# A change to a kernel

A Trainium2 kernel in Tile. Each change is traced through the code before it is run; then its result is given, and at the end why.

## The inputs

From the reference program:

~~~python
D_MODEL = 1024
BATCH = 1
SEQ = 512
DEPTH = 2
N_MIXERS = 2
N_A_LAYERS = (DEPTH + 1) // 2
N_B_LAYERS = DEPTH // 2
DA_HEADS = 8
DA_HEAD_DIM = 64
DA_V_DIM = 2 * DA_HEAD_DIM
Q_BLOCK = 128
REL_BUCKETS = 32
REL_MAX_EXACT = REL_BUCKETS // 2
REL_MAX_DIST = 128
SGU_CHUNK = 128
SGU_WIDTH = D_MODEL
SGU_GROUPS = 8
SGU_GROUP_DIM = SGU_WIDTH // SGU_GROUPS
D_FF = 2816
N_MOD = 9
EPS = 1e-6
NEG_INF = -1e30
kernel_name = 'hybrid_diffattn_sgu_macaron'
_drawn_inputs = setup_inputs
def setup_inputs(seed: int = 0) -> dict:
    key = jax.random.key(seed)
    ks = jax.random.split(key, 32)
    D, F = D_MODEL, D_FF
    gain = lambda k, shape: 1.0 + _normal(k, shape, 0.1)
    return {
        'x': _normal(ks[0], (BATCH, SEQ, D), 1.0),
        'c': _normal(ks[1], (BATCH, D), 1.0),
        'rel_bias': _normal(ks[2], (REL_BUCKETS, DA_HEADS), 0.5),
        'ada_w': _normal(ks[3], (DEPTH, D, N_MOD * D), 0.5 * D ** -0.5),
        'ada_b': _normal(ks[4], (DEPTH, N_MOD * D), 0.02),
        'ln_ffn1': gain(ks[5], (DEPTH, D)),
        'ffn1_wg': _normal(ks[6], (DEPTH, D, F), D ** -0.5),
        'ffn1_wu': _normal(ks[7], (DEPTH, D, F), D ** -0.5),
        'ffn1_wd': _normal(ks[8], (DEPTH, F, D), F ** -0.5),
        'ln_mix': gain(ks[9], (DEPTH, D)),
        'ln_ffn2': gain(ks[10], (DEPTH, D)),
        'ffn2_wg': _normal(ks[11], (DEPTH, D, F), D ** -0.5),
        'ffn2_wu': _normal(ks[12], (DEPTH, D, F), D ** -0.5),
        'ffn2_wd': _normal(ks[13], (DEPTH, F, D), F ** -0.5),
        'ln_out': gain(ks[14], (DEPTH, D)),
        'attn_w_qkv': _normal(ks[15], (N_A_LAYERS, D, 3 * D), D ** -0.5),
        'attn_q_norm': gain(ks[16], (N_A_LAYERS, DA_HEAD_DIM)),
        'attn_k_norm': gain(ks[17], (N_A_LAYERS, DA_HEAD_DIM)),
        'attn_lq1': _normal(ks[18], (N_A_LAYERS, DA_HEAD_DIM), 0.1),
        'attn_lk1': _normal(ks[19], (N_A_LAYERS, DA_HEAD_DIM), 0.1),
        'attn_lq2': _normal(ks[20], (N_A_LAYERS, DA_HEAD_DIM), 0.1),
        'attn_lk2': _normal(ks[21], (N_A_LAYERS, DA_HEAD_DIM), 0.1),
        'attn_subln': gain(ks[22], (N_A_LAYERS, DA_V_DIM)),
        'attn_w_o': _normal(ks[23], (N_A_LAYERS, D, D), D ** -0.5),
        'sgu_w_in': _normal(ks[24], (N_B_LAYERS, D, 2 * SGU_WIDTH), D ** -0.5),
        'sgu_ln_g': gain(ks[25], (N_B_LAYERS, SGU_WIDTH)),
        'sgu_ln_b': _normal(ks[26], (N_B_LAYERS, SGU_WIDTH), 0.02),
        'sgu_w_s': _normal(ks[27], (N_B_LAYERS, SGU_GROUPS, SGU_CHUNK, SGU_CHUNK), SGU_CHUNK ** -0.5),
        'sgu_b_s': gain(ks[28], (N_B_LAYERS, SGU_GROUPS, SGU_CHUNK)),
        'sgu_w_out': _normal(ks[29], (N_B_LAYERS, SGU_WIDTH, D), SGU_WIDTH ** -0.5),
    }
def setup_inputs(seed=0):
    import zlib
    import numpy as np
    out = dict(_drawn_inputs(seed))
    spreads = {}
    factors = {'ln_ffn2': 2.696,
     'attn_q_norm': 4.105,
     'attn_k_norm': 4.92,
     'attn_lq2': 8.0,
     'attn_lk2': 6.542,
     'attn_subln': 2.725,
     'sgu_ln_g': 3.618,
     'sgu_ln_b': 8.0}
    for name, (base, spread) in spreads.items():
        noise = np.random.default_rng([zlib.crc32(name.encode()), seed]).standard_normal(out[name].shape)
        drawn = base * np.exp(spread * noise) if base else spread * noise
        out[name] = __import__('jax').numpy.asarray(drawn.astype(out[name].dtype))
    for name, factor in factors.items():
        out[name] = (out[name] * factor).astype(out[name].dtype)
    return out
~~~

## The kernel

This version passes the check below. Parts that the changes do not touch are left out, as marked.

~~~python
import math
from contextlib import ExitStack
import numpy as np
import concourse.bass as bass
import concourse.tile as tile
from concourse import mybir
from concourse.masks import make_identity, make_lower_triangular
from concourse._compat import with_exitstack
F32 = mybir.dt.float32
F32R = mybir.dt.float32r
U32 = mybir.dt.uint32
I32 = mybir.dt.int32
AF = mybir.ActivationFunctionType
ALU = mybir.AluOpType
AX = mybir.AxisListType
P = 128
S = 512
D = 1024
KT = D // P
FF = 2816
FT = FF // P
H = 8
HD = 64
NB = S // P
EPS = 1e-6
NEG = -1e30
BUCKETS = 32
MAX_EXACT = 16
MAX_DIST = 128
NCOL = 640
def _bucket_runs():
# ... lines 32 to 38 left out
    for y in range(1, S + 1):
        if y == S or b[y] != b[lo]:
            runs.append((lo, y, int(b[lo])))
            lo = y
    return runs
class InOrder:
    def __init__(self, tc, eng):
        self.tc, self.eng, self.on = tc, eng, False
    def __getattr__(self, name):
        f = getattr(self.eng, name)
        def call(*a, **kw):
            r = f(*a, **kw)
            return self.tc.keep_in_program_order(r) if self.on else r
        return call
@with_exitstack
def macaron_kernel(ctx: ExitStack, tc: tile.TileContext, T: dict, out: bass.AP):
    nc = tc.nc
    V, A, PE, G, SY = (InOrder(tc, e) for e in (nc.vector, nc.scalar, nc.tensor, nc.gpsimd, nc.sync))
    def in_order(on, *engines):
        for e in engines:
            e.on = on
    cst = ctx.enter_context(tc.tile_pool(name="cst", bufs=1))
    tiny = ctx.enter_context(tc.tile_pool(name="tiny", bufs=4))
    hxp = ctx.enter_context(tc.tile_pool(name="hxp", bufs=1))
    wrp = ctx.enter_context(tc.tile_pool(name="wrp", bufs=4))
    whp = ctx.enter_context(tc.tile_pool(name="whp", bufs=5))
    apool = ctx.enter_context(tc.tile_pool(name="apool", bufs=24))
    npool = ctx.enter_context(tc.tile_pool(name="npool", bufs=2))
    accp = ctx.enter_context(tc.tile_pool(name="accp", bufs=1))
    psm = ctx.enter_context(tc.tile_pool(name="psm", bufs=6, space=bass.MemoryType.PSUM))
    pss = ctx.enter_context(tc.tile_pool(name="pss", bufs=2, space=bass.MemoryType.PSUM))
    dram = ctx.enter_context(tc.tile_pool(name="dram", bufs=1, space=bass.MemoryType.DRAM))
    uid = [0]
    def nm(s):
        uid[0] += 1
        return f"{s}_{uid[0]}"
    def mm_bank():
        return psm.tile([P, 512], F32, tag="mm", name=nm("mm"))
    def sm_bank():
        return pss.tile([P, 512], F32, tag="sm", name=nm("sm"))
    def a_tile(dt=F32):
        return apool.tile([P, S], dt, tag="a", name=nm("a"))
    def tt(out, a, b, op):
        V.tensor_tensor(out=out, in0=a, in1=b, op=op)
    def ts(out, a, s1, op0, s2=None, op1=None):
        if op1 is None:
            V.tensor_scalar(out=out, in0=a, scalar1=s1, scalar2=None, op0=op0)
        else:
            V.tensor_scalar(out=out, in0=a, scalar1=s1, scalar2=s2, op0=op0, op1=op1)
    def stt(out, a, s, b, op0, op1):
        V.scalar_tensor_tensor(out=out, in0=a, scalar=s, in1=b, op0=op0, op1=op1)
    def rsqrt(v, n):
        if n <= 4:
            y = tiny.tile([P, 32], F32, tag="rq_y", name=nm("rq_y"))
            G.tensor_tensor(out=y[:, :n], in0=v, in1=mhalf[:, :n], op=ALU.pow)
            return y[:, :n]
        i = tiny.tile([P, 32], U32, tag="rq_i", name=nm("rq_i"), bufs=2)
        j = tiny.tile([P, 32], I32, tag="rq_j", name=nm("rq_j"), bufs=2)
# ... lines 97 to 99 left out
        for it in range(3):
            t = tiny.tile([P, 32], F32, tag="rq_t", name=nm("rq_t"), bufs=2)
            tt(t[:, :n], y, y, ALU.mult)
            u = tiny.tile([P, 32], F32, tag="rq_u", name=nm("rq_u"), bufs=2)
            stt(u[:, :n], t[:, :n], -0.5, v, ALU.mult, ALU.mult)
            z = tiny.tile([P, 32], F32, tag="rq_y", name=nm("rq_y"))
# ... lines 106 to 108 left out
    ident = cst.tile([P, P], F32, name="ident")
    make_identity(nc, ident)
    mhalf = cst.tile([P, 32], F32, name="mhalf")
    V.memset(mhalf, -0.5)
    ones = cst.tile([P, 1], F32, name="ones")
    V.memset(ones, 1.0)
    warm = tiny.tile([P, 1], F32, tag="warm", name="warm")
    A.activation(warm, ones, AF.Silu)
    ones_f = a_tile()[:, :P]
    V.memset(ones_f, 1.0)
    ones_r = cst.tile([P, P], F32R, name="ones_r")
    V.tensor_copy(out=ones_r, in_=ones_f)
    x = [hxp.tile([P, S], F32, name=f"x{d}") for d in range(KT)]
    h_hi = [hxp.tile([P, S], F32R, name=f"hh{d}") for d in range(KT)]
    h_lo = [hxp.tile([P, S], F32R, name=f"hl{d}") for d in range(KT)]
    ada_w, ada_b = T["ada_w"], T["ada_b"]
    plan = []
    def add_w(key, parts, k, n):
        plan.append(dict(key=key, parts=parts, k=k, n=n, kind="w"))
    def wsrc(w, r0, k, c0, n):
        return w[r0 : r0 + k * P, c0 : c0 + n].rearrange("(k p) c -> p k c", p=P)
    class Stream:
        def __init__(self):
            self.nload = 0
            self.ahead = 1
            self.nconv = 0
            self.done = {}
            self.raw = {}
        def load(self, i):
            it = plan[i]
            if it["kind"] == "s":
                for name, src in it["parts"]:
                    r = raw_block(name)
                    SY.dma_start(out=r.rearrange("p (k c) -> p k c", k=4), in_=src)
                    it["raw"][name] = r
                return
            r = wrp.tile([P, 1024], F32, tag="wr", name=nm("wr"))
            k, n = it["k"], it["n"]
            v = r[:, : k * n].rearrange("p (k c) -> p k c", k=k)
            for off, cnt, src in it["parts"]:
                SY.dma_start(out=v[:, :, off : off + cnt], in_=src)
            self.raw[i] = r
        def conv(self, i):
            it = plan[i]
            if it["kind"] == "s":
                self.done[it["key"]] = sum_block(it)
                return
            r = self.raw.pop(i)
            k, n = it["k"], it["n"]
            if it["kind"] == "ada":
                ada_step(it["key"], r)
                return
            tot = k * n
            hi = whp.tile([P, 1024], F32R, tag="wh", name=nm("wh"))
            lo = whp.tile([P, 1024], F32R, tag="wl", name=nm("wl"))
            A.copy(out=hi[:, :tot], in_=r[:, :tot])
            tt(lo[:, :tot], r[:, :tot], hi[:, :tot].bitcast(F32), ALU.subtract)
            self.done[it["key"]] = tuple(
                z[:, :tot].rearrange("p (k c) -> p k c", k=k) for z in (hi, lo)
            )
        def get(self, key):
            pos = next(i for i, it in enumerate(plan) if it["key"] == key)
            while self.nload < min(len(plan), pos + 1 + self.ahead):
                self.load(self.nload)
                self.nload += 1
            while self.nconv < min(len(plan), self.nload, pos + 2):
                self.conv(self.nconv)
                self.nconv += 1
            flush_late()
            return self.done.pop(key)
    st = Stream()
    BLOCKS = ("A", "C+D", "C+D-A", "B", "A-C", "B+A-C-D", "D")
    fast_pool = [None]
    def raw_block(name):
        if name in "AB":
            return wrp.tile([P, 1024], F32, tag="wr", name=nm("wr"))
        return fast_pool[0].tile([P, 1024], F32, tag="wq", name=nm("wq"), bufs=3)
    def sum_block(it):
        raw, name = it["raw"], it["name"]
        if name == "C+D":
            raw["S"] = fast_pool[0].tile([P, 1024], F32, tag="ws", name=nm("ws"), bufs=1)
            tt(raw["S"], raw["C"], raw["D"], ALU.add)
            r = raw["S"]
        elif name == "C+D-A":
            r = raw["S"]
            tt(r, r, raw["A"], ALU.subtract)
        elif name == "A-C":
            r = raw["A"]
            tt(r, r, raw.pop("C"), ALU.subtract)
        elif name == "B+A-C-D":
            r = raw["B"]
            tt(r, r, raw.pop("S"), ALU.subtract)
        else:
            r = raw[name]
        hi = whp.tile([P, 1024], F32R, tag="wh", name=nm("wh"))
        lo = whp.tile([P, 1024], F32R, tag="wl", name=nm("wl"))
        A.copy(out=hi, in_=r)
        tt(lo, r, hi.bitcast(F32), ALU.subtract)
        if name in ("A-C", "B+A-C-D", "D"):
            del raw[{"A-C": "A", "B+A-C-D": "B", "D": "D"}[name]]
        return tuple(z.rearrange("p (k c) -> p k c", k=4) for z in (hi, lo))
    mod = {}
    acc_of = {}
    def finish_mod(l, m, ps):
        o = cst.tile([P, KT], F32, name=f"mod{l}_{m}")
        b = adab[l][:, m * KT : (m + 1) * KT]
        if m % 3 == 0:
            tt(o, ps, b, ALU.add)
        elif m % 3 == 1:
            t = tiny.tile([P, KT], F32, tag="modt", name=nm("modt"))
            tt(t, ps, b, ALU.add)
            stt(o, t, 1.0, gains[l][m // 3], ALU.add, ALU.mult)
        elif m == 5:
            tt(o, ps, b, ALU.add)
        else:
            tt(o, ps, b, ALU.add)
            ts(o, o, 0.5, ALU.mult)
        mod[(l, m)] = o
    def ada_step(key, w):
        _, l, m, j = key
        if j == 0:
            acc_of[(l, m)] = accp.tile([P, D], F32, tag="acc", name=nm("acc"))
        a = acc_of[(l, m)]
        if j == 0:
            ts(a, w, c_col[:, j : j + 1], ALU.mult)
        else:
            stt(a, w, c_col[:, j : j + 1], a, ALU.mult, ALU.add)
        if j == KT - 1:
            for q in range(2):
                split_of[(l, m, q)] = split(a[:, q * S : (q + 1) * S])
            late.append([1, l, m])
    late, split_of = [], {}
    def flush_late(force=False):
        for it in list(late):
            if pend:
                return
            it[0] -= 1
            if it[0] <= 0 or force:
                late.remove(it)
                _, l, m = it
                col = tiny.tile([P, KT], F32, tag="mcol", name=nm("mcol"))
                for q in range(2):
                    hi, lo = split_of.pop((l, m, q))
                    ps = sm_bank()
                    PE.matmul(ps, lhsT=ones_r, rhs=hi, start=True, stop=False)
                    PE.matmul(ps, lhsT=ones_r, rhs=lo, start=False, stop=True)
                    for d in range(4):
                        jk = tiny.tile([P, P], F32, tag="junk", name=nm("junk"), bufs=1)
                        V.tensor_tensor_reduce(
                            out=jk, in0=ps[:, d * P : (d + 1) * P], in1=ident, scale=1.0, scalar=0.0,
                            op0=ALU.mult, op1=ALU.add, accum_out=col[:, 4 * q + d : 4 * q + d + 1],
                        )
                finish_mod(l, m, col)
    ffn_w = {
        (0, 1): (T["ffn1_wg"][0], T["ffn1_wu"][0], T["ffn1_wd"][0]),
        (0, 2): (T["ffn2_wg"][0], T["ffn2_wu"][0], T["ffn2_wd"][0]),
        (1, 1): (T["ffn1_wg"][1], T["ffn1_wu"][1], T["ffn1_wd"][1]),
        (1, 2): (T["ffn2_wg"][1], T["ffn2_wu"][1], T["ffn2_wd"][1]),
    }
    def groups_of(first):
        if first:
            h1 = [[0, 1, 2]] + [[f, f + 1] for f in range(3, 11, 2)] + [[11]]
            h2 = [[f, f + 1] for f in range(12, 22, 2)]
        else:
            h1 = [[f, f + 1] for f in range(0, 12, 2)]
            h2 = [[f, f + 1] for f in range(12, 22, 2)]
        return h1, h2
    def kchunks(n):
        return [(k, min(4, n - k)) for k in range(0, n, 4)]
    def add_k(key, w, r0, nk, c0, n):
        for k0, kn in kchunks(nk):
            add_w(key + (k0,), [(0, n, wsrc(w, r0 + k0 * P, kn, c0, n))], kn, n)
    def get_k(key, nk):
        for k0, kn in kchunks(nk):
            hi, lo = st.get(key + (k0,))
            yield k0, kn, hi, lo
    def plan_down(tag, w, r0, n, final=False):
        pairs = range(2) if final and n > 4 else range(4)
        for pr in pairs:
            add_k((tag, pr), w, r0, n, pr * 256, 256)
        if final and n > 4:
            for k0 in range(0, n, 2):
                add_w((tag, "f", k0), [(0, 512, wsrc(w, r0 + k0 * P, 2, 512, 512))], 2, 512)
    FAST = ((0, 2), (1, 1), (1, 2))
    def fast_parts():
        quads = [[list(range(f, f + 4))] for f in range(6, 22, 4)]
        return [[[0, 1], [2, 3], [4, 5]]] + quads
    def plan_fast(l, b):
        wg, wu, wd = ffn_w[(l, b)]
        parts = fast_parts()
        for n, part in enumerate(parts):
            for fts in part:
                f0 = fts[0]
                for m, w in (("g", wg), ("u", wu)):
                    if len(fts) == 2:
                        add_k((m, l, b, f0), w, 0, KT, f0 * P, 2 * P)
                        continue
                    raw = {}
                    block = lambda i, j: wsrc(w, 4 * j * P, 4, (f0 + 2 * i) * P, 2 * P)
                    loads = {"A": [("A", block(0, 0))], "C+D": [("C", block(1, 0)), ("D", block(1, 1))],
                             "B": [("B", block(0, 1))]}
                    for name in BLOCKS:
                        plan.append(dict(key=("s", m, l, b, f0, name), kind="s", name=name, raw=raw,
                                         parts=loads.get(name, ())))
            plan_down(("d", l, b, n), wd, part[0][0] * P, sum(map(len, part)), n == len(parts) - 1)
    def plan_ffn(l, b):
        if (l, b) in FAST:
            return plan_fast(l, b)
        wg, wu, wd = ffn_w[(l, b)]
        first = (l, b) == (0, 1)
        for hf, gr in enumerate(groups_of(first)):
            for fts in gr:
                n = len(fts) * P
                if len(fts) == 3:
                    for k in range(KT):
                        add_w(("u0", k), [(0, n, wsrc(wg, k * P, 1, 0, n)), (n, n, wsrc(wu, k * P, 1, 0, n))], 1, 2 * n)
                else:
                    add_k(("g", l, b, fts[0]), wg, 0, KT, fts[0] * P, n)
                    add_k(("u", l, b, fts[0]), wu, 0, KT, fts[0] * P, n)
            f0 = gr[0][0]
            nf = sum(len(g) for g in gr)
            plan_down(("d", l, b, hf), wd, f0 * P, nf, hf == 1)
    plan_ffn(0, 1)
    w_qkv, w_o = T["attn_w_qkv"][0], T["attn_w_o"][0]
    def plan_proj(p):
        for k0 in range(0, KT, 2):
            add_w(("qk", p, k0), [(i * 256, 256, wsrc(w_qkv, k0 * P, 2, i * D + p * 256, 256)) for i in range(2)], 2, 512)
        add_k(("v", p), w_qkv, 0, KT, 2 * D + p * 256, 256)
    for p in range(4):
        plan_proj(p)
    plan_down(("o", 0), w_o, 0, 4)
    plan_down(("o", 1), w_o, 4 * P, 4, True)
    n_mix = len(plan)
    plan_ffn(0, 2)
    plan_ffn(1, 1)
    n_gate = len(plan)
    w_in, w_out = T["sgu_w_in"][0], T["sgu_w_out"][0]
    for cc in range(2):
        for k0 in range(0, KT, 2):
            add_w(("sv", cc, k0), [(0, 512, wsrc(w_in, k0 * P, 2, D + cc * 512, 512))], 2, 512)
    for cc in range(4):
        add_k(("su", cc), w_in, 0, KT, cc * 256, 256)
    plan_down(("s",), w_out, 0, KT, True)
    plan_ffn(1, 2)
    adas = [(l, m) for l in range(2) for m in range(9)][0:]
    adas = [a for a in adas if a not in ((0, 0), (0, 1))]
    items = []
    for l, m in adas:
        for j in range(KT):
            items.append(
                dict(
                    key=("ada", l, m, j),
                    kind="ada",
                    k=1,
                    n=D,
                    parts=[(0, D, wsrc(ada_w[l], j * P, 1, m * D, D))],
                )
            )
    merged = []
    rest, room = 0, 0.0
    for i, it in enumerate(plan):
        merged.append(it)
        if not items:
            continue
        rest -= 1
        if items[0]["key"][1] == 0:
            put = i >= 8
        else:
            if i < n_mix:
                continue
            if it["kind"] == "s":
                room += 0.88 * 2.9 - 2.4
            else:
                room += it["k"] * it["n"] / 1024 * (0.88 * 5.4 - (2.0 if it["key"][0] in ("g", "u") else 2.7))
            room = min(room, 2.0)
            put = room >= 1.6 or i >= n_gate + 8
        if rest <= 0 and put:
            room = max(room - 1.6, 0.0)
            merged.append(items.pop(0))
            if merged[-1]["key"][3] == KT - 1:
                rest = 3
    assert not items
    plan[:] = merged
    in_order(True, V, A, PE, G, SY)
    rows0 = a_tile()
    SY.dma_start(out=rows0[0:KT, :P], in_=T["c"].rearrange("o (k p) -> (o k) p", p=P))
    nc.scalar.dma_start(out=rows0[0:72, P : 2 * P], in_=ada_b[0].rearrange("(r p) -> r p", p=P))
    nc.scalar.dma_start(out=rows0[0:KT, 2 * P : 3 * P], in_=T["ln_ffn1"][0].rearrange("(r p) -> r p", p=P))
    start_pool = tc.tile_pool(name="start", bufs=2)
    sp = start_pool.__enter__()
    xtok = [[a_tile(), a_tile()] for t in range(NB)]
    xa = T["x"].rearrange("o s d -> (o s) d")
    ada_t = {}
    def load_x(q):
        for t in range(NB):
            SY.dma_start(out=xtok[t][q], in_=xa[t * P : (t + 1) * P, q * S : (q + 1) * S])
    def load_ada(k, m):
        w = ada_t[k, m] = sp.tile([P, KT, P], F32, tag="ada0", name=nm("ada0"), bufs=6)
        SY.dma_start(
            out=w, in_=ada_w[0][:, m * D + k * P : m * D + (k + 1) * P].rearrange("(k p) c -> p k c", p=P)
        )
    def load_w(k):
        st.load(k)
        st.nload += 1
    load_x(0)
    load_x(1)
    load_ada(0, 1)
    load_ada(0, 0)
    load_w(0)
    for k in (1, 2):
        load_ada(k, 1)
        load_ada(k, 0)
        load_w(k)
    c_col = cst.tile([P, KT], F32, name="c_col")
    cols0 = cst.tile([P, 80], F32, name="cols0")
    pc = sm_bank()
    PE.transpose(pc[:, :KT], rows0[0:KT, :P], ident[:KT, :KT])
    PE.transpose(pc[:, KT : KT + 72], rows0[0:72, P : 2 * P], ident[:72, :72])
    PE.transpose(pc[:, KT + 72 : KT + 80], rows0[0:KT, 2 * P : 3 * P], ident[:KT, :KT])
    A.activation(c_col, pc[:, :KT], AF.Silu)
    A.copy(out=cols0, in_=pc[:, KT : KT + 80])
    adab = [cols0[:, 0:72], None]
    gains = [[cols0[:, 72:80], None, None], None]
    gout = [None, None]
    par = {}
    def small_inputs():
        rows = a_tile()
        for l in range(2):
            c0 = l * P
            nc.gpsimd.dma_start(out=rows[0:72, c0 : c0 + P], in_=ada_b[l].rearrange("(r p) -> r p", p=P))
            for i, name in enumerate(("ln_ffn1", "ln_mix", "ln_ffn2", "ln_out")):
                nc.gpsimd.dma_start(
                    out=rows[72 + 8 * i : 80 + 8 * i, c0 : c0 + P], in_=T[name][l].rearrange("(r p) -> r p", p=P)
                )
        for i, name in enumerate(("attn_q_norm", "attn_k_norm")):
# ... lines 444 to 447 left out
    def small_columns(rows):
        for l, n in ((0, 107), (1, 104)):
            pr = sm_bank()
            PE.transpose(pr[:, :n], rows[:n, l * P : (l + 1) * P], ident[:n, :n])
            cc = cst.tile([P, P], F32, name=f"cols{l + 1}")
# ... lines 453 to 456 left out
            if l == 0:
                par["qn"], par["kn"] = cc[:, 104:105], cc[:, 105:106]
                par["sub"] = cst.tile([P, 1], F32, name="sub_col")
                ts(par["sub"], cc[:, 106:107], 0.8, ALU.mult)
    def attn_inputs():
# ... lines 462 to 469 left out
        sc = dram.tile([H, NCOL], F32, name="sc")
        nc.gpsimd.dma_start(out=sc[:, :S], in_=tab[:H])
        nc.gpsimd.dma_start(out=sc[:, S:], in_=tail[:H, : NCOL - S])
        par["bias"] = dram.tile([H, P, S], F32, name="bias")
# ... lines 474 to 480 left out
        par["ls"] = cst.tile([P, 2], F32, name="ls")
# ... lines 482 to 484 left out
    def bcast_tokens(r, tts, dst):
        for i, t in enumerate(tts):
            PE.matmul(
                dst[:, i * P : (i + 1) * P],
                lhsT=r[:, t : t + 1].broadcast_to([P, P]),
                rhs=ident,
                start=True,
                stop=True,
            )
    class Norm:
        def __init__(self, Acol, sh, pre=None):
            self.A, self.sh, self.pre = Acol, sh, pre
            self.n = {}
            self.ssq = npool.tile([P, S], F32, tag="ssq", name=nm("ssq"), bufs=1)
            if pre is not None:
                self.ss2 = npool.tile([P, S], F32, tag="ss2", name=nm("ss2"), bufs=1)
                self.A2 = cst.tile([P, KT], F32, name=nm("A2"))
                tt(self.A2, Acol, pre, ALU.mult)
        def add(self, d, sl):
            for gi, dst in ((0, self.ssq), (1, getattr(self, "ss2", None))):
# ... lines 505 to 510 left out
                else:
                    sq = npool.tile([P, S], F32, tag="sq", name=nm("sq"))
# ... lines 513 to 515 left out
        def s1(self, hf):
            ps = sm_bank()
            for i in range(2):
                t0 = (2 * hf + i) * P
                PE.matmul(ps[:, i : i + 1], lhsT=self.ssq[:, t0 : t0 + P], rhs=ones, start=True, stop=True)
                if self.pre is not None:
                    PE.matmul(ps[:, 2 + i : 3 + i], lhsT=self.ss2[:, t0 : t0 + P], rhs=ones, start=True, stop=True)
            n = 2 if self.pre is None else 4
            v = tiny.tile([P, 4], F32, tag="nv", name=nm("nv"))
            ts(v[:, 0:2], ps[:, 0:2], 1.0 / D, ALU.mult, EPS, ALU.add)
            if self.pre is not None:
                m = tiny.tile([P, 2], F32, tag="nw", name=nm("nw"))
# ... lines 528 to 530 left out
            self.r = r[:, 0:2]
            if self.pre is not None:
                self.rr = r[:, 2:4]
        def s2(self, hf):
            R = sm_bank()
            bcast_tokens(self.r if self.pre is None else self.rr, (0, 1), R)
            if self.pre is not None:
                for i in range(2):
                    PE.matmul(R[:, 256 + i * P : 256 + (i + 1) * P],
                              lhsT=self.r[:, i : i + 1].broadcast_to([P, P]), rhs=ident, start=True, stop=True)
            sl = slice(hf * 256, hf * 256 + 256)
            for k in range(KT):
                make_h(k, sl, R[:, :256], (self.A2 if self.pre is not None else self.A), self.sh)
            if self.pre is not None:
                Rx = a_tile()[:, :256]
                V.tensor_copy(out=Rx, in_=R[:, 256:])
                rescale.append((sl, self.pre, Rx))
    pend = []
    rescale = []
    def rescale_x():
        in_order(True, V)
        while rescale:
            sl, pre, Rx = rescale.pop()
            for k in range(KT):
                stt(x[k][:, sl], x[k][:, sl], pre[:, k : k + 1], Rx, ALU.mult, ALU.mult)
        in_order(False, V)
    def tick():
        if pend:
            pend.pop(0)()
    def make_h(k, sl, R, Acol, sh):
        n = sl.stop - sl.start
        t = a_tile() if n == S else npool.tile([P, 256], F32, tag="t", name=nm("t"))
        stt(t, x[k][:, sl], Acol[:, k : k + 1], R, ALU.mult, ALU.mult)
        A.activation(h_hi[k][:, sl], t, AF.Identity, bias=sh[:, k : k + 1])
        stt(h_lo[k][:, sl], t, sh[:, k : k + 1], h_hi[k][:, sl].bitcast(F32), ALU.add, ALU.subtract)
    def mm3(ps, w_hi, w_lo, a_hi, a_lo, first, last):
        PE.matmul(ps, lhsT=w_hi, rhs=a_hi, start=first, stop=False)
        PE.matmul(ps, lhsT=w_hi, rhs=a_lo, start=False, stop=False)
        PE.matmul(ps, lhsT=w_lo, rhs=a_hi, start=False, stop=last)
    def glu(pg, pu, fp):
        s = fp.tile([P, S], F32, tag="silu", name=nm("silu"))
        A.activation(s, pg, AF.Silu)
        tt(s, s, pu, ALU.mult)
        return split(s)
    def split(v):
        hi, lo = a_tile(F32R), a_tile(F32R)
        A.copy(out=hi, in_=v)
        tt(lo, v, hi.bitcast(F32), ALU.subtract)
        return hi, lo
    def tm_block(dst, W, t):
        tok = slice(t * P, t * P + P)
        for k0, kn, wh, wl in W:
            for k in range(kn):
                kk = k0 + k
                PE.matmul(dst, lhsT=h_hi[kk][:, tok], rhs=wh[:, k], start=kk == 0, stop=False)
                PE.matmul(dst, lhsT=h_hi[kk][:, tok], rhs=wl[:, k], start=False, stop=False)
                PE.matmul(dst, lhsT=h_lo[kk][:, tok], rhs=wh[:, k], start=False, stop=kk == KT - 1)
    def token_major(key, done):
        W = list(get_k(key, KT))
        for tp in range(2):
            ps = mm_bank()
            for t2 in range(2):
                tm_block(ps[:, t2 * 256 : t2 * 256 + 256], W, 2 * tp + t2)
                if t2 == 1:
                    done(tp, ps)
                yield 2.6
    def token_wide(key, done):
        W = [(k0, 2) + st.get(key + (k0,)) for k0 in range(0, KT, 2)]
        for t in range(NB):
            ps = mm_bank()
            for q in range(2):
                tm_block(ps, W[2 * q : 2 * q + 2], t)
                if q == 1:
                    done(t, ps)
                yield 2.75
    def down(tag, acts, gate, norm=None):
        for _ in down_g(tag, acts, gate, norm):
            pass
    def down_g(tag, acts, gate, norm=None):
        na = len(acts)
        full = slice(0, S)
        halves = [slice(0, 256), slice(256, 512)]
        def evac(ps, d, sl):
            stt(x[d][:, sl], ps, gate[:, d : d + 1], x[d][:, sl], ALU.mult, ALU.add)
            if norm is not None:
                norm.add(d, sl)
        def block(ps, wh, wl, c, k0, kn, sl):
            cs = slice(c * P, c * P + P)
            for k in range(kn):
                hi, lo = acts[k0 + k]
                mm3(ps, wh[:, k, cs], wl[:, k, cs], hi[:, sl], lo[:, sl], k0 + k == 0, k0 + k == na - 1)
        def later(hf):
            return [lambda: norm.s1(hf), lambda: norm.s2(hf)]
# ... lines 624 to 634 left out
        if na > 4:
            W = [(k0, 2) + st.get((tag, "f", k0)) for k0 in range(0, na, 2)]
# ... lines 637 to 655 left out
        else:
            W = [next(iter(get_k((tag, pr), na))) for pr in range(4)]
            for hf in range(2):
                for d in range(KT):
# ... lines 660 to 662 left out
                    evac(ps[:, :256], d, halves[hf])
                    if hf == 1 and d in (1, 5):
                        tick()
                if hf == 0:
                    pend.extend(later(0))
        pend.extend(later(1))
    def ffn(l, b, norm_next):
        gate = lambda: mod[(l, 2 if b == 1 else 8)]
        with tc.tile_pool(name=nm("ffn"), bufs=2) as fp:
            h1, h2 = groups_of((l, b) == (0, 1))
            for hf, gr in enumerate((h1, h2)):
                acts = []
                for gi, fts in enumerate(gr):
                    n = len(fts)
# ... lines 677 to 681 left out
                    elif hf == 0 and gi == 0:
                        pu = [mm_bank() for _ in fts]
                        G = list(get_k(("g", l, b, fts[0]), KT))
                        U = list(get_k(("u", l, b, fts[0]), KT))
                        for tf in range(2):
                            sl = slice(tf * 256, tf * 256 + 256)
                            for k in range(KT):
                                if tf == 0 and k in (2, 6):
                                    tick()
                                for W, pp in ((G, pg), (U, pu)):
# ... lines 692 to 696 left out
                    else:
                        for key in "gu":
                            if key == "u":
                                pu = [mm_bank() for _ in fts]
# ... lines 701 to 707 left out
                    for i in range(n):
                        acts.append(glu(pg[i], pu[i], fp))
                    if gi == 1:
                        rescale_x()
# ... lines 712 to 714 left out
                if hf == 0:
                    down(("d", l, b, 0), acts, gate())
                else:
                    down(("d", l, b, 1), acts, gate(), norm_next())
    def first_pair(l, b, fts, pg, pu):
        G_ = list(get_k(("g", l, b, fts[0]), KT))
        U_ = list(get_k(("u", l, b, fts[0]), KT))
        for tf in range(2):
            sl = slice(tf * 256, tf * 256 + 256)
            for k in range(KT):
                if tf == 0 and k in (2, 6):
                    tick()
                for W, pp in ((G_, pg), (U_, pu)):
# ... lines 728 to 732 left out
    def products(l, b, fts, pg, pu):
        for key, pp in (("g", pg), ("u", pu)):
            for k0, kn, wh, wl in get_k((key, l, b, fts[0]), KT):
                for i in range(len(fts)):
                    cs = slice(i * P, i * P + P)
                    for k in range(kn):
                        mm3(pp[i], wh[:, k, cs], wl[:, k, cs], h_hi[k0 + k], h_lo[k0 + k],
                            k0 + k == 0, k0 + k == KT - 1)
    def ffn_fast(l, b, norm_next):
        gate = lambda: mod[(l, 2 if b == 1 else 8)]
        t0, t1 = slice(0, 256), slice(256, 512)
        with tc.tile_pool(name=nm("fast"), bufs=1) as fp:
            fast_pool[0] = fp
            parts = fast_parts()
            def pair(fts, first):
                pg, pu = [mm_bank() for _ in range(2)], [mm_bank() for _ in range(2)]
                if first:
                    first_pair(l, b, fts, pg, pu)
                else:
                    products(l, b, fts, pg, pu)
                acts, s = [], fp.tile([P, 4, S], F32, tag="gt", name=nm("gt"))
                for i in range(2):
                    A.activation(s[:, i], pg[i], AF.Silu)
                    tt(s[:, i], s[:, i], pu[i], ALU.mult)
                    acts.append(split(s[:, i]))
                return acts
            acts = pair(parts[0][0], True) + pair(parts[0][1], False)
            rescale_x()
            acts += pair(parts[0][2], False)
            top, bot = (fp.tile([P, 4, S], F32, tag=t, name=nm(t)) for t in ("gt", "ut"))
            for k in range(KT):
                tt((top, bot)[k // 4][:, k % 4], h_hi[k].bitcast(F32), h_lo[k].bitcast(F32), ALU.add)
            tt(top[:, :, t0], top[:, :, t1], top[:, :, t0], ALU.subtract)
            tt(top[:, :, t1], bot[:, :, t1], top[:, :, t1], ALU.subtract)
            tt(bot[:, :, t1], bot[:, :, t1], top[:, :, t0], ALU.subtract)
            tt(bot[:, :, t0], bot[:, :, t0], bot[:, :, t1], ALU.subtract)
            def operand(v):
                his, los = [], []
                for q in range(2):
                    hi, lo = (a_tile(F32R).rearrange("p (k t) -> p k t", k=2) for _ in range(2))
                    A.copy(out=hi, in_=v[:, 2 * q : 2 * q + 2])
                    tt(lo, v[:, 2 * q : 2 * q + 2], hi.bitcast(F32), ALU.subtract)
                    his += [hi[:, k] for k in range(2)]
                    los += [lo[:, k] for k in range(2)]
                return his, los
            ops = {
                "A": ([h_hi[k][:, t0] for k in range(4)], [h_lo[k][:, t0] for k in range(4)]),
                "B": ([h_hi[k][:, t0] for k in range(4, 8)], [h_lo[k][:, t0] for k in range(4, 8)]),
                "B+A-C-D": ([h_hi[k][:, t1] for k in range(4, 8)], [h_lo[k][:, t1] for k in range(4, 8)]),
                "C+D": operand(top[:, :, t0]),
                "C+D-A": operand(bot[:, :, t1]),
                "A-C": operand(top[:, :, t1]),
            }
            for k in range(4):
                A.copy(out=h_hi[k][:, t1], in_=bot[:, k, t0])
                tt(h_lo[k][:, t1], bot[:, k, t0], h_hi[k][:, t1].bitcast(F32), ALU.subtract)
            ops["D"] = ([h_hi[k][:, t1] for k in range(4)], [h_lo[k][:, t1] for k in range(4)])
            down(("d", l, b, 0), acts, gate())
            def product(bank, m, f0, name, first=False):
                wh, wl = st.get(("s", m, l, b, f0, name))
                hi, lo = ops[name]
                for e in range(2):
                    cs = slice(e * P, e * P + P)
                    ps = bank[:, e * 256 : e * 256 + 256]
                    for k in range(4):
                        for j, (w_, h_) in enumerate(((wh, hi), (wh, lo), (wl, hi))):
                            PE.matmul(ps, lhsT=w_[:, k, cs], rhs=h_[k], start=first and e == k == j == 0,
                                      stop=e == 1 and k == 3 and j == 2, skip_group_check=True)
            for n, part in enumerate(parts[1:], 1):
                f0 = part[0][0]
                tiles, last = [], []
                for m in "gu":
                    t = fp.tile([P, 4, S], F32, tag=m + "t", name=nm(m + "t"))
                    v = lambda i, sl: t[:, 2 * i : 2 * i + 2, sl]
                    X, Y, Z = mm_bank(), mm_bank(), mm_bank()
                    x3, y3, z3 = (z.rearrange("p (e t) -> p e t", e=2) for z in (X, Y, Z))
                    product(X, m, f0, "A", True)
                    product(Z, m, f0, "C+D", True)
                    A.copy(out=v(0, t0), in_=x3)
                    product(X, m, f0, "C+D-A")
                    A.copy(out=v(1, t1), in_=z3)
                    A.copy(out=v(0, t1), in_=x3)
                    product(Y, m, f0, "B", True)
                    tt(v(0, t0), v(0, t0), y3, ALU.add)
                    product(X, m, f0, "A-C")
                    tt(v(1, t1), v(1, t1), x3, ALU.add)
                    product(Z, m, f0, "B+A-C-D")
                    tt(v(0, t1), v(0, t1), z3, ALU.add)
                    product(X, m, f0, "D")
                    tiles.append(t)
                    last.append(x3)
                    if m == "g":
                        A.activation(t[:, 0:2], t[:, 0:2], AF.Silu)
                        A.activation(v(1, t1), v(1, t1), AF.Silu)
                        A.activation(v(1, t0), x3, AF.Silu)
                g, u = tiles
                tt(g[:, 0:2], g[:, 0:2], u[:, 0:2], ALU.mult)
                acts = [split(g[:, i]) for i in range(2)]
                tt(g[:, 2:4, t1], g[:, 2:4, t1], u[:, 2:4, t1], ALU.mult)
                tt(g[:, 2:4, t0], g[:, 2:4, t0], last[1], ALU.mult)
                acts += [split(g[:, i]) for i in range(2, 4)]
                if n == len(parts) - 1:
                    down(("d", l, b, n), acts, gate(), norm_next())
                else:
                    down(("d", l, b, n), acts, gate())
            fast_pool[0] = None
    sp2 = tiny.tile([P, 2, NB], F32, tag="ss0", name="sp2")
    sh0 = cst.tile([P, KT], F32, name="sh0")
    A0 = cst.tile([P, KT], F32, name="A0")
    pg_of = {0: sm_bank()}
    def take_x(q):
        for t in range(NB):
            sq = a_tile()
            A.activation(sq, xtok[t][q], AF.Square, accum_out=sp2[:, q, t : t + 1])
        for k in range(4 * q, 4 * q + 4):
            pt = mm_bank()
            for t in range(NB):
                PE.transpose(pt[:, t * P : (t + 1) * P], xtok[t][q][:, (k % 4) * P : (k % 4 + 1) * P], ident)
            (V.tensor_copy if q == 0 else A.copy)(out=x[k], in_=pt)
    def mods_direct(m, col):
        w = ada_t.pop((0, m))
        for kk in range(KT):
            PE.matmul(pg_of[0][:, col : col + 1], lhsT=w[:, kk], rhs=c_col[:, kk : kk + 1],
                      start=kk == 0, stop=kk == KT - 1)
    def shift_done(k):
        tt(sh0[:, k : k + 1], pg_of[k][:, 0:1], cols0[:, k : k + 1], ALU.add)
    def scale_done(k):
        tmp = tiny.tile([P, 1], F32, tag="st", name=nm("st"))
        tt(tmp, pg_of[k][:, 1:2], cols0[:, KT + k : KT + k + 1], ALU.add)
        stt(A0[:, k : k + 1], tmp, 1.0, cols0[:, 72 + k : 73 + k], ALU.add, ALU.mult)
    def mul(k, m, lo, hi):
        w = ada_t[k, m]
        for kk in range(lo, hi):
            A.activation(w[:, kk], w[:, kk], AF.Identity, scale=c_col[:, kk : kk + 1])
    def scale_sum(k):
        w = ada_t[k, 1]
        for kk in range(4):
            stt(w[:, kk], w[:, kk + 4], c_col[:, kk + 4 : kk + 5], w[:, kk], ALU.mult, ALU.add)
        tt(w[:, 0:2], w[:, 0:2], w[:, 2:4], ALU.add)
    def shift_sum(k):
        w = ada_t[k, 0]
        for n in (4, 2):
            tt(w[:, :n], w[:, :n], w[:, n : 2 * n], ALU.add)
    def over_partitions(k, m):
        if m == 1:
            pg_of[k] = sm_bank()
        for i in range(2):
            PE.matmul(pg_of[k][:, m : m + 1], lhsT=ada_t[k, m][:, i], rhs=ones, start=i == 0, stop=i == 1)
    h_t = {}
    def h_scaled(k, R):
        t = h_t[k] = a_tile()
        stt(t, x[k], A0[:, k : k + 1], R, ALU.mult, ALU.mult)
    def h_high(k):
        A.activation(h_hi[k], h_t[k], AF.Identity, bias=sh0[:, k : k + 1])
    def h_low(k):
        stt(h_lo[k], h_t.pop(k), sh0[:, k : k + 1], h_hi[k].bitcast(F32), ALU.add, ALU.subtract)
    w_parts = {}
    def w_high(k):
        hi = whp.tile([P, 1024], F32R, tag="wh", name=nm("wh"))
        lo = whp.tile([P, 1024], F32R, tag="wl", name=nm("wl"))
        w_parts[k] = st.raw.pop(k)[:, :768], hi[:, :768], lo[:, :768]
        A.copy(out=w_parts[k][1], in_=w_parts[k][0])
        st.nconv += 1
    def w_low(k):
        r, hi, lo = w_parts[k]
        tt(lo, r, hi.bitcast(F32), ALU.subtract)
    take_x(0)
    take_x(1)
    ss = tiny.tile([P, NB], F32, tag="ss1", name="ss0")
    tt(ss, sp2[:, 0], sp2[:, 1], ALU.add)
    v0 = tiny.tile([P, NB], F32, tag="v0", name="v0")
# ... lines 904 to 916 left out
    A.copy(out=R0, in_=pR)
# ... lines 918 to 956 left out
    with tc.tile_pool(name="attn", bufs=2) as at:
        le = tiny.tile([P, 2], F32, tag="le", name="le")
        A.activation(le, par["ls"], AF.Exp)
        nlam = cst.tile([P, 1], F32, name="nlam")
# ... lines 961 to 963 left out
        R = {}
        def proj(p):
            res = R[p] = {}
            sst = tiny.tile([P, 32], F32, tag="qss", name=nm("qss"))
            qk = at.tile([P, NB, 512], F32, tag="qk", name=nm("qk"), bufs=1)
            v = at.tile([P, NB, 256], F32, tag="v", name=nm("v"))
            def take_qk(t, ps):
                A.copy(out=qk[:, t], in_=ps)
                sq = a_tile()
                A.activation(sq, qk[:, t], AF.Square)
                V.reduce_sum(out=sst[:, t * 8 : t * 8 + 8], in_=sq.rearrange("p (g d) -> p g d", d=HD), axis=AX.X)
            def take_v(tp, ps):
                A.copy(out=v[:, 2 * tp : 2 * tp + 2].rearrange("p t c -> p (t c)"), in_=ps)
            def norm_qk():
                vv = tiny.tile([P, 32], F32, tag="qv", name=nm("qv"))
                ts(vv, sst, 1.0 / HD, ALU.mult, EPS, ALU.add)
                r = rsqrt(vv, 32)
                for tp in range(2):
                    f = qk[:, 2 * tp : 2 * tp + 2].rearrange("p t (g d) -> p (t g) d", d=HD)
                    tt(f, f, r[:, tp * 16 : tp * 16 + 16].unsqueeze(2).broadcast_to([P, 16, HD]), ALU.mult)
            def turn(key, gc, hh):
                pt = sm_bank()
                c0 = "qk".index(key) * 256 + hh * P
                for t in range(NB):
                    PE.transpose(pt[:, t * P : (t + 1) * P], qk[:, t, c0 : c0 + P], ident)
                z = at.tile([P, S], F32, tag="qkT", name=nm("qkT"), bufs=6)
                A.activation(z, pt, AF.Identity, scale=gc)
                res[key, hh] = z
# ... lines 992 to 1009 left out
        def stage_a(n):
            p, hh, i = steps[n]
            if hh == 0 and i == 0:
                MMs[p] = at.tile([P, 2, S], F32, tag="M", name=nm("M"), bufs=1)
                nc.sync.dma_start(out=MMs[p], in_=bias[2 * p : 2 * p + 2].rearrange("h p c -> p h c"))
            M = MMs[p][:, hh]
# ... lines 1016 to 1018 left out
            mx = tiny.tile([P, 2], F32, tag="mx", name=nm("mx"))
            sm = tiny.tile([P, 2], F32, tag="esum", name=nm("esum"))
            for cc in range(2):
                cs = slice(cc * HD, cc * HD + HD)
                L = mm_bank()
# ... lines 1024 to 1028 left out
            nmx = tiny.tile([P, 2], F32, tag="nmx", name=nm("nmx"))
# ... lines 1030 to 1033 left out
            rs = tiny.tile([P, 2], F32, tag="rs", name=nm("rs"))
            V.reciprocal(out=rs, in_=sm)
            nr = tiny.tile([P, 1], F32, tag="nr", name=nm("nr"))
# ... lines 1037 to 1040 left out
        def stage_b(n):
            p, hh, i = steps[n]
            w = (i + 1) * P
            e = es_of.pop(n)
            pt = sm_bank()
            for j in range(i + 1):
                PE.transpose(pt[:, j * P : (j + 1) * P], e[:, j * P : (j + 1) * P], ident)
            aT_of[n] = a_tile()
            A.copy(out=aT_of[n][:, :w], in_=pt[:, :w])
        def stage_c(n):
# ... lines 1051 to 1065 left out
            ss_ = tiny.tile([P, NB], F32, tag="oss", name=nm("oss"))
            V.reduce_sum(out=ss_[:, :nt], in_=sq.rearrange("p (t d) -> p t d", d=P), axis=AX.X)
            vv = tiny.tile([P, NB], F32, tag="ov", name=nm("ov"))
# ... lines 1069 to 1072 left out
            oo[p, hh, i + 1 - nt] = o
            waiting.append((n + (5 if nt == NB else 2), (p, hh, i + 1 - nt, nt)))
        def stage_d(p, hh, t0, nt):
            o = oo.pop((p, hh, t0))
# ... lines 1077 to 1089 left out
        def wo0():
            yield from down_g(("o", 0), [outs[p, hh] for p in range(2) for hh in range(2)], mod[(0, 5)])
        fillers = [proj(1), proj(2), proj(3), wo0()]
        debt = [0.0]
        def fill(us):
            debt[0] += us
            while debt[0] > 0 and fillers:
                t = next(fillers[0], None)
                if t is None:
                    fillers.pop(0)
                else:
                    debt[0] -= t
            if not fillers:
                debt[0] = 0.0
        NS = len(steps)
        waiting = []
        for n in range(NS):
# ... lines 1107 to 1114 left out
            if n >= 1:
                stage_b(n - 1)
            while waiting and waiting[0][0] <= n:
                stage_d(*waiting.pop(0)[1])
            fill(per * 0.35)
# ... lines 1120 to 1130 left out
        down(("o", 1), [outs[p, hh] for p in (2, 3) for hh in range(2)], mod[(0, 5)],
             Norm(mod[(0, 7)], mod[(0, 6)]))
    (ffn_fast if (0, 2) in FAST else ffn)(0, 2, lambda: Norm(mod[(1, 1)], mod[(1, 0)], pre=gout[0]))
    (ffn_fast if (1, 1) in FAST else ffn)(1, 1, lambda: Norm(mod[(1, 4)], mod[(1, 3)]))
    with tc.tile_pool(name="sgu", bufs=1) as sg:
        tril = sg.tile([P, P], F32, name="tril")
        make_lower_triangular(nc, tril)
        lng = sg.tile([P, D], F32, name="lng")
        nc.gpsimd.dma_start(out=lng, in_=T["sgu_ln_g"][0].partition_broadcast(P))
        lnb = sg.tile([P, D], F32, name="lnb")
        nc.gpsimd.dma_start(out=lnb, in_=T["sgu_ln_b"][0].partition_broadcast(P))
        bsb = sg.tile([P, 8, P], F32, name="bsb")
# ... lines 1143 to 1146 left out
        wT = sg.tile([P, 8, P], F32, name="wT")
# ... lines 1148 to 1159 left out
        mv = sg.tile([P, NB, 2], F32, name="mv")
        for t in range(NB):
            bs = tiny.tile([P, 2, 6], F32, tag="bst", name=nm("bst"))
# ... lines 1163 to 1165 left out
        lv_ = tiny.tile([P, NB], F32, tag="lnv", name="lnv")
# ... lines 1167 to 1175 left out
        for cc in range(4):
# ... lines 1177 to 1183 left out
            for e in range(2):
                u = a_tile()
                A.activation(u, pp[e], AF.Gelu)
                us.append(u)
        gated = []
        for g in range(8):
# ... lines 1190 to 1193 left out
            m = sg.tile([P, S], F32, tag="mixt", name=nm("mixt"), bufs=2)
            tt(m.rearrange("p (n t) -> p n t", t=P), ps.rearrange("p (n t) -> p n t", t=P),
               bsb[:, g].unsqueeze(1).broadcast_to([P, NB, P]), ALU.add)
            tt(m, m, us[g], ALU.mult)
            gated.append(split(m))
        down(("s",), gated, mod[(1, 5)], Norm(mod[(1, 7)], mod[(1, 6)]))
    oa = out.rearrange("o s d -> (o s) d")
    class FinalNorm(Norm):
        def __init__(self):
            Norm.__init__(self, None, None)
        def add(self, d, sl):
            Norm.add(self, d, sl)
            A.activation(x[d][:, sl], x[d][:, sl], AF.Identity, scale=gout[1][:, d : d + 1])
        def s2(self, hf):
            for t in (2 * hf, 2 * hf + 1):
                for q in range(2):
                    pt = mm_bank()
                    for k in range(4):
                        PE.transpose(pt[:, k * P : (k + 1) * P], x[4 * q + k][:, t * P : (t + 1) * P], ident)
                    y = a_tile()
                    A.activation(y, pt, AF.Identity, scale=self.r[:, t - 2 * hf : t - 2 * hf + 1])
                    nc.sync.dma_start(out=oa[t * P : (t + 1) * P, q * 512 : q * 512 + 512], in_=y)
    (ffn_fast if (1, 2) in FAST else ffn)(1, 2, FinalNorm)
    while pend:
        tick()
_INS = [
# ... lines 1220 to 1224 left out
def kernel(**inputs):
# ... lines 1226 to 1229 left out
    for name in _INS:
        a = np.ascontiguousarray(inputs[name])
        arrays[f"in_{name}_dram"] = a
        aps[name] = nc.dram_tensor(
            f"in_{name}_dram", a.shape, mybir.dt.from_np(a.dtype), kind="ExternalInput"
        ).ap()
    out = nc.dram_tensor("out_0_dram", (1, S, D), F32, kind="ExternalOutput").ap()
# ... lines 1237 to 1241 left out
~~~

## The check

Each version is built for the chip and then run in the instruction-level simulator with its race detector on. The run must end, and the outputs must be finite and agree with the reference within bounds. A version can fail by a data race, a semaphore race, a deadlock, NaN or inf, wrong values, a read of memory that it has not written, or a refusal by the build. The simulator fills memory that was never written with NaN and refuses most reads of bytes that still belong to an earlier tile. Tile gives a tile its slot at its first write; tiles of one tag take their slots in the order in which the code first writes them, while other ready work may be reordered; a deadlock over slots is found when the kernel is built.

## Change 1, to the kernel above

~~~diff
--- before.py
+++ after.py
@@ -289,7 +289,7 @@
         if final and n > 4:
             for k0 in range(0, n, 2):
                 add_w((tag, "f", k0), [(0, 512, wsrc(w, r0 + k0 * P, 2, 512, 512))], 2, 512)
-    FAST = ((0, 2), (1, 1), (1, 2))
+    FAST = ((0, 2), (1, 2))
     def fast_parts():
         quads = [[list(range(f, f + 4))] for f in range(6, 22, 4)]
         return [[[0, 1], [2, 3], [4, 5]]] + quads
~~~

### Trace

1. The diff has one hunk. It removes (1, 1) from `FAST`, so `plan_ffn(1,1)` emits plain pair blocks, and the call becomes `ffn(1, 1, ...)`. Touched: plan order and placement of the ada items, tags "wr" (4 slots), "wh"/"wl" (5), "a" (24), "acc" (1), "mm" banks, and the pool fp. Parts of `ffn` and `down_g` are left out; they are not guessed at.

2. Plan keys. For (1,1) `groups_of(False)` gives six pairs in h1 and five in h2. The plan has 24 g/u items, 12 down items (4 pairs of columns by chunks 4,4,4), 20 g/u items, then 6 + 5. The printed gets use matching keys, so key lookup closes.

3. Item indices before merging. (0,1): 8+16+4+12+20+6+5 = 71. Projections 24 give 95, the o items 8 give 103 = `n_mix`. Fast (0,2): 12 + 8 + 4*(14+4) = 92, so 103..194. Plain (1,1) starts at 195: h1 products are 195..218, `("d",1,1,0)` is 219..230, and `n_gate` = 262.

4. Ada placement for layer 1. A g/u item adds 2.752, a full down item 2.052, a half one 1.026, an "s" item 0.152; the cap is 2.0 and each put takes 1.6. m=0 goes behind 103..110. m=1 goes behind 113, 114, 115, 117, 119, 121, 124, 134. m=2: 137..140, 148, 155, 156, 157. m=3: 160, 168, 173..176, 184, 191. m=4: 194, 195..201. After that every plain item permits a put, and `rest = 3` skips two: m=5 at 204..211, m=6 at 214..221, m=7 at 224..231, m=8 at 234..241.

5. Are the mods ready in Python order? `mod[(1,2)]` is planned before 195, and (1,3), (1,4) before 202, while the norm is made at the end of (1,1). No missing key; `assert not items` holds too.

6. Does the final down starve "wh"? Its f items are 257..261 with no ada left, so five W tiles are held and `get` converts a sixth, the sv block. That sixth write waits for the oldest W. The matmuls on W need no later weight, and in-order mode on V was switched off by `rescale_x`, so this alone need not block. It is not counted.

7. Does tag "a" hold everything? `glu` ends in `split(s)`, two `a_tile`s per feature tile. h1 has 12 feature tiles: 24 tiles, all slots of `apool`. The down has four column pairs, each summing over all 12 acts, so no act is released before the matmuls of pair 3, whose weights are items 228, 229, 230.

8. What asks for "a" meanwhile? The last m=6 ada block lies behind item 221. `get` at 221 converts pos+1, so `ada_step` reaches `split_of[(l, m, q)] = split(a[...])` after all 24 acts were first written. The hi tile is a 25th live tile and must wait for an act to be freed, which means weights 228 first.

9. What does that wait hold? The m=6 accumulator is still to be read by the split, and `accp` has one slot. The m=7, j=0 `ts(a, w, ...)` behind item 224 first-writes the next "acc" tile and waits. Its raw block stays in "wr". The blocks for j=1, 2, 3 behind 225, 226, 227 chain on that accumulator and stay as well.

10. Count "wr": the ada raws behind 224, 225, 226, 227 hold slots 1, 2, 3, 4. The raw tile of item 228 is the next first write of that tag and finds none. Thus 228 waits on ada j=0, that on "acc", that on the m=6 split, that on an act slot, and that on the matmuls with 228. Reordering ready work cannot break the ring, since each edge is a slot or data need.

11. Test against (0,1), which also holds 24 acts. Its down is 28..39; the m that ends in it ends behind 35, and the next begins behind 38. Only two ada raws (38, 39) are stuck before the last down weight, and four slots suffice. The counts agree with a passing base. In the old fast (1,1) only 6 feature tiles, 12 slots, were held in the first down.

12. Does the omitted code of `down_g` change this? `plan_down` fixes the weight order, and pair 3 needs every act whatever the loop shape.

13. Values and PSUM use show no other fault in printed lines. The forecast is a slot cycle in the first down of (1,1), certain on every schedule and found when the kernel is built.

Verdict before the run: it deadlocks (chance of passing: 5 in 100).

### Result

The version deadlocked.

~~~text
DeadlockException: Deadlock detected!
Tile acc_2166_11367 (needed by I-11368, InstTensorScalarPtr from kernel.py::50) is waiting for a slot of tag 'acc' of pool 'accp' (bufs=1); all of that tag's slots are held by acc_2092_10971.
Tile a_2139_11238 (needed by I-11240, InstTensorCopy from kernel.py::50) is waiting for a slot of tag 'a' of pool 'apool' (bufs=24); all of that tag's slots are held by a_1961_10326, a_1962_10327, a_1964_10333, a_1965_10334, a_2005_10514, a_2006_10515, a_2008_10521, a_2009_10522, a_2028_10672, a_2029_10673, a_2031_10679, a_2032_10680, a_2054_10822, a_2055_10823, a_2057_10829, a_2058_10830, a_2094_11000, a_2095_11001, a_2097_11007, a_2098_11008, a_2120_11150, a_2121_11151, a_2123_11157, a_2124_11158.
Tile wr_2174_11432 (needed by I-11433, InstDMACopy from kernel.py::50) is waiting for a slot of tag 'wr' of pool 'wrp' (bufs=4); all of that tag's slots are held by wr_2156_11299, wr_2162_11335, wr_2169_11397, wr_2173_11430.
If the tiles on a line above must be live at the same time, raise bufs= for their tag or give some of them another tag.
  line 1237, in kernel: with tile.TileContext(nc) as tc:
~~~

## Trying a fix

Steps 8 to 10 found this ring: a_2139 is the 25th live "a" tile, acc_2166 waits on acc_2092, and wr_2174 finds four held slots. A repair must keep ada blocks out of ("d", 1, 1, 0), the window in which twelve activation pairs fill `apool`.

~~~diff
--- before.py
+++ after.py
@@ -382,5 +382,5 @@
                 room += it["k"] * it["n"] / 1024 * (0.88 * 5.4 - (2.0 if it["key"][0] in ("g", "u") else 2.7))
             room = min(room, 2.0)
-            put = room >= 1.6 or i >= n_gate + 8
+            put = it["key"][0] != ("d", 1, 1, 0) and (room >= 1.6 or i >= n_gate + 8)
         if rest <= 0 and put:
             room = max(room - 1.6, 0.0)
~~~

No ada block now sits behind items 219 to 230, so all weights of the first down load unhindered. m=6 ends behind 233 and m=7 behind 243. m=8 ends behind 254, inside the final down, where 20 activation tiles plus 4 split tiles just fill the 24 slots. The five held W tiles with a sixth converted remain a risk, but (0, 1) has the same count and passes. A pass is likely. Chance of passing: 83 in 100.

The patched version passed the check.

The pass confirms that the ring is gone and that a sixth "wh" block behind five held ones closes no other; it was not run on a chip. The try's "(0, 1) has the same count" is false: an ada block stands behind the last f item of (0, 1), item 70, so `get` converts that block there and not a sixth weight. The patch cures the fault: it moves the ada blocks from m=6, j=5 on, in the same order, behind item 231 and later ones, and drops none. "A repair must keep ada blocks out" is too strong: delaying the block that triggers the m=6 split past the last weight, or giving the splits a tag of their own with enough slots, would break this ring too. Neither was run, and a tag of their own needs SBUF room.

## Why change 1 failed

The rule that decides the case, shown by the code and the message: a tag's slot frees only after its tile's last use, for the act tiles here their last reader, and here those readers need the next "wr" tile.

Before the change the first fast down of (1,1) also held 24 "a" tiles, twelve from acts and twelve from `operand`. What protected it was placement: m=5 ended behind item 216, after that down's last weight, 214, so no split fell inside it.

On a chip. The build stops while the instructions are being ordered, so no program exists and nothing reaches a chip.

The trace in hindsight. The forecast was right. Steps 8 to 10 decided it, and the three waits in the message match them.

Step 11 has two false statements. "Only two ada raws (38, 39) are stuck before the last down weight": the last weight is item 39 and its ada block follows it, so one raw is stuck, the one behind 38. "only 6 feature tiles, 12 slots, were held in the first down": `operand` runs before that `down` and holds 12 more, 24 in all.

Steps 7 and 12 lean on the left-out body of `down_g`; the list of 24 held tiles settles that doubt. Step 6's "wh" doubt is not reached by the failing build; the patched version gets past it and passes.

To carry over. When a change alters how many tiles of a shared tag stay live across a weight stream, or where other work is interleaved with that stream, place the interleaved work item by item: check whether a step needing that tag falls before the last weight the live tiles wait for, and whether the raw blocks that queue behind that step can fill the weight tag. Here 24 tiles were live in the first down before and after the change; the placement differed.
